# A change to a kernel

A Trainium2 kernel in Tile. Each change is traced through the code before it is run; then its result is given, and at the end why.

## The inputs

From the reference program:

~~~python
D_MODEL = 1024
BATCH = 1
SEQ = 512
DEPTH = 1
D_MIX = D_MODEL
MLSTM_WIDTH = D_MIX // 2
MLSTM_HEADS = 4
MLSTM_HEAD_DIM = MLSTM_WIDTH // MLSTM_HEADS
MLSTM_CHUNK = 64
CONV_WIDTH = 4
POOL_WIDTH = D_MIX - MLSTM_WIDTH
POOL_WINDOWS = (2, 4, 8, 16)
POOL_GROUPS = len(POOL_WINDOWS)
POOL_GROUP_DIM = POOL_WIDTH // POOL_GROUPS
N_IN = 4 * MLSTM_WIDTH + 2 * MLSTM_HEADS + POOL_WIDTH
N_EXPERTS = 32
TOP_K = 4
D_FF = D_MODEL
SWIGLU_LIMIT = 7.0
SWIGLU_ALPHA = 1.702
EXPERT_BLOCK = 128
EPS = 1e-5
kernel_name = "hybrid_mlstm_pool_moe_block"
_drawn_inputs = setup_inputs
def setup_inputs(seed: int = 0) -> dict:
    key = jax.random.key(seed)
    ks = jax.random.split(key, 20)
    f32 = jnp.float32
    L_, D, E, F, H = DEPTH, D_MODEL, N_EXPERTS, D_FF, MLSTM_HEADS
    nrm = lambda k, shape, s: jax.random.normal(k, shape, f32) * s
    x = jax.random.normal(ks[0], (BATCH, SEQ, D), f32)
    norm1_g = 1.0 + nrm(ks[1], (L_, D), 0.02)
    w_in = nrm(ks[2], (L_, D, N_IN), D ** -0.5)
    ig_b = nrm(ks[3], (L_, H), 0.1)
    fg_b = jnp.broadcast_to(jnp.linspace(3.0, 6.0, H, dtype=f32), (L_, H)) + nrm(ks[4], (L_, H), 0.1)
    conv_w = nrm(ks[5], (L_, CONV_WIDTH, 2 * MLSTM_WIDTH), CONV_WIDTH ** -0.5)
    head_norm_g = 1.0 + nrm(ks[6], (L_, MLSTM_WIDTH), 0.02)
    pool_w = nrm(ks[7], (L_, POOL_GROUPS, POOL_GROUP_DIM, POOL_GROUP_DIM), POOL_GROUP_DIM ** -0.5)
    pool_scale = 1.0 + nrm(ks[8], (L_, POOL_WIDTH), 0.02)
    w_out = nrm(ks[9], (L_, D_MIX, D), D_MIX ** -0.5)
    norm2_g = 1.0 + nrm(ks[10], (L_, D), 0.02)
    w_router = nrm(ks[11], (L_, D, E), D ** -0.5)
    b_router = nrm(ks[12], (L_, E), 0.01)
    w_gate = nrm(ks[13], (L_, E, D, F), D ** -0.5)
    b_gate = nrm(ks[14], (L_, E, F), 0.01)
    w_up = nrm(ks[15], (L_, E, D, F), D ** -0.5)
    b_up = nrm(ks[16], (L_, E, F), 0.01)
    w_down = nrm(ks[17], (L_, E, F, D), F ** -0.5)
    b_down = nrm(ks[18], (L_, E, D), 0.01)
    normf_g = 1.0 + nrm(ks[19], (D,), 0.02)
    return {"x": x, "norm1_g": norm1_g, "w_in": w_in, "ig_b": ig_b, "fg_b": fg_b,
            "conv_w": conv_w, "head_norm_g": head_norm_g, "pool_w": pool_w,
            "pool_scale": pool_scale, "w_out": w_out, "norm2_g": norm2_g,
            "w_router": w_router, "b_router": b_router, "w_gate": w_gate,
            "b_gate": b_gate, "w_up": w_up, "b_up": b_up, "w_down": w_down,
            "b_down": b_down, "normf_g": normf_g}
def setup_inputs(seed=0):
    import zlib
    import numpy as np
    out = dict(_drawn_inputs(seed))
    spreads = {}
    factors = {'ig_b': 64.0,
     'head_norm_g': 2.67,
     'b_router': 2.748,
     'b_gate': 25.351,
     'b_up': 26.509,
     'b_down': 24.212,
     'normf_g': 22.781,
     'pool_scale': 2.836}
    for name, (base, spread) in spreads.items():
        noise = np.random.default_rng([zlib.crc32(name.encode()), seed]).standard_normal(out[name].shape)
        drawn = base * np.exp(spread * noise) if base else spread * noise
        out[name] = __import__('jax').numpy.asarray(drawn.astype(out[name].dtype))
    for name, factor in factors.items():
        out[name] = (out[name] * factor).astype(out[name].dtype)
    return out
~~~

## The kernel

This version passes the check below. Parts that the changes do not touch are left out, as marked.

~~~python
from contextlib import ExitStack
import concourse.bass as bass
import concourse.tile as tile
from concourse import mybir
from concourse.masks import make_identity
from concourse._compat import with_exitstack
F32 = mybir.dt.float32
FR = mybir.dt.float32r
BF = mybir.dt.bfloat16
F16 = mybir.dt.float16
I32 = mybir.dt.int32
U32 = mybir.dt.uint32
AF = mybir.ActivationFunctionType
OP = mybir.AluOpType
AX = mybir.AxisListType
PSUM = bass.MemoryType.PSUM
DRAM = bass.MemoryType.DRAM
S, D = 512, 1024
NT = S // 128
NK = D // 128
H, DH = 4, 128
NE = 32
WINDOWS = (2, 4, 8, 16)
EPS = 1e-5
LIMIT = 7.0
ALPHA = 1.702
NB = 4
BIG = 4096
RING = 5
NRAW = 2
YS = 5
WARM = (5, 4, 10)
LN = 0
FIN = "D2 D0 D1 E2 s0 f0 s1 f1 s2 E0 a2 q2 f2 s3 f3 n2 m2 E1 a0 q0 a1 n0 m0 q1 p2 n1 p0 m1 p1 d3 a3 q3 n3 m3 p3"
RD = 2
ENDM = ("PE", "DVE", "Activation", "Pool")
HA = (False, False)
GU_STEPS = {0: 2, 1: 2, 30: 4, 31: 4, NE: 1}
D_STEPS = {NE: 1}
DBG = {}
CA = 2
PB = 2
MAN = ()
ME = (0,)
@with_exitstack
def tile_block(ctx, tc, x, norm1_g, w_in, ig_b, fg_b, conv_w, head_norm_g, pool_w, pool_scale,
               w_out, norm2_g, w_router, b_router, w_gate, b_gate, w_up, b_up, w_down, b_down,
               normf_g, out):
    nc = tc.nc
    pe, act, dve, gp, sp = nc.tensor, nc.scalar, nc.vector, nc.gpsimd, nc.sync
    def dump(name, ap):
        if name in DBG:
            sp.dma_start(DBG[name], ap)
    const = ctx.enter_context(tc.tile_pool(name="const", bufs=1))
    dram = ctx.enter_context(tc.tile_pool(name="dram", bufs=1, space=DRAM))
    h2d = dram.tile([S * 4, 256], F32, name="h2d")
    yd = dram.tile([S * 4, 256], F32, name="yd")
    md = dram.tile([H, S], F32, name="md")
    ident = const.tile([128, 128], F32, name="ident")
    iota_e = const.tile([128, NE], F32, name="iota_e")
    iota_eb = const.tile([128, 128], F16, name="iota_eb")
    tok4 = const.tile([128, NT], F32, name="tok4")
    qbig = const.tile([128, 1], F32, name="qbig")
    def iotas(pool):
        for dst, pattern, base, mult in ((iota_e, [[1, NE]], 0, 0), (iota_eb, [[16, 32], [1, 4]], 0, 0),
                                         (tok4, [[512, NT]], -BIG, 4)):
            i = pool.tile([128, 128], I32, name="iota_i", tag="iota_i", bufs=4)[:, :dst.shape[1]]
            gp.iota(i, pattern=pattern, base=base, channel_multiplier=mult)
            gp.tensor_copy(dst, i)
        i2 = pool.tile([128, 128], I32, name="iota_j", tag="iota_j", bufs=1)[:, :1]
        gp.iota(i2, pattern=[[0, 1]], base=0, channel_multiplier=1)
        dve.tensor_scalar(i2, i2, 5, None, op0=OP.arith_shift_right)
        dve.tensor_scalar(qbig, i2, float(BIG), None, op0=OP.add)
    gates_k = const.tile([128, NT, 4], F32, name="gates_k")
    v8 = const.tile([128, NT, 8], F32, name="v8")
    ebk = const.tile([128, NT, 4], F32, name="ebk")
    sfk = const.tile([128, NT, 4], I32, name="sfk")
    gi = const.tile([128, NE * NB], I32, name="gi")
    gs = const.tile([128, NE * NB], F32, name="gs")
    cnt = const.tile([1, NE + 1], I32, name="cnt")
    nhalf = const.tile([128, 4], F32, name="nhalf")
    gp.memset(nhalf, -0.5)
    nsq = const.tile([128, 4], F32, name="nsq")
    def rstd_of(pool, src, junk, to=None):
        ssq = pool.tile([128, 1], F32, name="ssq", tag="ssq", bufs=2) if to is None else to[:, 0:1]
        act.activation(junk, src, AF.Square, accum_out=ssq)
        r = pool.tile([128, 1], F32, name="rs", tag="rs", bufs=2) if to is None else to[:, 1:2]
        gp.tensor_scalar(r, ssq, 1.0 / D, EPS, op0=OP.mult, op1=OP.add)
        gp.tensor_tensor(r, r, nhalf[:, 0:1], op=OP.pow)
        return r
    wsrc = [w[0].rearrange("e (p c) f -> e p c f", c=8) for w in (w_gate, w_up, w_down)]
    chunks = []
    way = [("gu", 0)]
    for e in range(1, NE):
        way += [("gu", e), ("d", e - 1)] if e < NE - 1 else [("d", e - 1), ("gu", e)]
    way.append(("d", NE - 1))
    for kind, e in way:
        chunks += [(kind, e, i) for i in range(4 if kind == "gu" else 2)]
    slots, W, state, final = [], {}, [0], []
    def load_chunks(n, held=(False, False), rest=None):
        for _ in range(n):
            i = state[0]
            if i >= len(chunks):
                return
            state[0] += 1
            kind, e, j = key = chunks[i]
            pool, tag = slots[i % len(slots)]
            w = W[key] = pool.tile([128, 4, D], F32, name=tag, tag=tag, bufs=1)
            def load(half, w=w, kind=kind, e=e, j=j):
                if held[half]:
                    tc.keep_in_program_order(gp.memset(w[:, 2 * half, 0:1], 0.0))
                c = 2 * j if kind == "gu" else 4 * j + 2 * half
                sp.dma_start(w[:, 2 * half:2 * half + 2], wsrc[half if kind == "gu" else 2][e, :, c:c + 2, :])
            load(0)
            if rest is not None or i == len(chunks) - 1:
                (final if rest is None else rest).append(load)
            else:
                load(1)
    def ring_tile():
        assert state[0] >= len(chunks)
        pool, tag = slots[state[0] % len(slots)]
        state[0] += 1
        return pool.tile([128, 4, D], F32, name=tag, tag=tag, bufs=1)
    def open_pool(name, side):
        return ctx.enter_context(tc.tile_pool(name=name, bufs=1, side=side))
    def open_ring(n, side=None):
        pool = open_pool("ring", side)
        slots.extend((pool, f"wr{i}") for i in range(n))
    wp = open_pool("wp", None)
    g = dict(locals())
    open_ring(RING, "right")
    mixer(tc, nc, ctx, g)
    moe(tc, nc, ctx, g)
    overflow(tc, nc, ctx, g)
def mixer(tc, nc, ctx, g):
    pe, act, dve, gp, sp = nc.tensor, nc.scalar, nc.vector, nc.gpsimd, nc.sync
    const, wp, ident, rstd_of, x, md = (g[k] for k in ("const", "wp", "ident", "rstd_of", "x", "md"))
    w_in, w_out, load_chunks, open_pool = (g[k] for k in ("w_in", "w_out", "load_chunks", "open_pool"))
    cx = ExitStack()
    pp = cx.enter_context(tc.tile_pool(name="mxp", bufs=1, space=PSUM))
    mc = cx.enter_context(tc.tile_pool(name="mc", bufs=1))
    ones_bf = mc.tile([128, 128], BF, name="ones_bf")
    gp.memset(ones_bf, 1.0)
    gp.affine_select(ident, ones_bf, pattern=[[1, 128]], compare_op=OP.is_equal, fill=0.0, base=0,
                     channel_multiplier=-1)
    upper = mc.tile([128, 128], BF, name="upper")
    gp.affine_select(upper, ones_bf, pattern=[[1, 128]], compare_op=OP.is_gt, fill=0.0, base=0,
                     channel_multiplier=-1)
    masks = mc.tile([128, NT, NE], BF, name="masks")
    ci = ExitStack()
    mx = ci.enter_context(tc.tile_pool(name="mx", bufs=1))
    ip = ci.enter_context(tc.tile_pool(name="ip", bufs=1))
    cv = ExitStack()
    av = cv.enter_context(tc.tile_pool(name="av", bufs=1))
    def bank(tag, bufs):
        return pp.tile([128, 512], F32, name=tag, tag=tag, bufs=bufs)
    hhi = ip.tile([128, NK, S], FR, name="hhi")
    hlo = ip.tile([128, NK, S], FR, name="hlo")
    wraw = wp.tile([128, NRAW, D], F32, name="wraw", tag="wraw")
    whi = wp.tile([128, 4, D], FR, name="whi", tag="whi")
    wlo = wp.tile([128, 4, D], FR, name="wlo", tag="wlo")
    hm = wp.tile([128, NT, 512], F32, name="hm", tag="hm")
    turn = {"raw": 0, "split": 0}
    def piece(src, to=None):
        i = turn["raw"] = (turn["raw"] + (to is None)) % NRAW
        rv = (wraw[:, i] if to is None else to).rearrange("p (k n) -> p k n", k=src.shape[1])
        sp.dma_start(rv, src)
        return rv
    def split(rv, low=dve):
        i = turn["split"] = (turn["split"] + 1) % 4
        h3 = whi[:, i].rearrange("p (k n) -> p k n", k=rv.shape[1])
        l3 = wlo[:, i].rearrange("p (k n) -> p k n", k=rv.shape[1])
        act.activation(h3, rv, AF.Copy)
        low.tensor_tensor(l3, rv, h3.bitcast(F32), op=OP.subtract)
        return h3, l3
    def rows_piece(col, i, to=None):
        return piece(w_in[0, i * 256:(i + 1) * 256, col:col + 512].rearrange("(k p) n -> p k n", p=128), to)
    def cols_piece(col):
        return piece(w_in[0, :, col:col + 128].rearrange("(k p) n -> p k n", p=128))
    vs = av.tile([128, NT, H, 130], F32, name="vs")
    n1 = tc.tile_pool(name="n1", bufs=1)
    np_ = n1.__enter__()
    xt = [np_.tile([128, D], F32, name=f"x{t}") for t in range(NT)]
    ldx = lambda t: sp.dma_start(xt[t], x[0, t * 128:(t + 1) * 128, :])
    g1r = np_.tile([1, D], F32, name="g1r")
    sp.dma_start(g1r, g["norm1_g"])
    ones = np_.tile([1, 128], F32, name="ones")
    gp.memset(ones, 1.0)
    ldx(0)
    wv = [rows_piece(1024, 0), rows_piece(1024, 1)]
    ldx(1)
    hm2 = hm.rearrange("p (i t) c -> p i (t c)", i=2)
    wv += [rows_piece(1024, i, hm2[:, i - 2]) for i in (2, 3)]
    ldx(2)
    ldx(3)
    act.activation(g["nsq"], g["nhalf"], AF.Square)
    wg_raw = np_.tile([128, NK, 8], F32, name="wg_raw")
    sp.dma_start(wg_raw, w_in[0, :, 2048:2056].rearrange("(k p) n -> p k n", p=128))
    igb = mx.tile([H, 2], F32, name="igb")
    sp.dma_start(igb[:, 0:1], g["ig_b"].rearrange("l h -> h l"))
    sp.dma_start(igb[:, 1:2], g["fg_b"].rearrange("l h -> h l"))
    prow = np_.tile([128, 128], F32, name="prow")
    gp.memset(prow, 0.0)
    sp.dma_start(prow[0:32, :], g["conv_w"][0].rearrange("w (g p) -> (w g) p", p=128))
    sp.dma_start(prow[32:36, :], g["pool_scale"].rearrange("l (g p) -> (l g) p", p=128))
    sp.dma_start(prow[36:44, :], g["norm2_g"].rearrange("l (g p) -> (l g) p", p=128))
    sp.dma_start(prow[44:48, :], g["head_norm_g"].rearrange("l (g p) -> (l g) p", p=128))
    gp.memset(vs[:, :, :, 128:130], 1.0)
    wg = np_.tile([128, NK, 100], FR, name="wg")
    gp.memset(wg.bitcast(F32), 0.0)
    cT = mx.tile([128, NT, 36], F32, name="cT")
    pcols = mc.tile([128, 48], F32, name="pcols")
    g["iotas"](np_)
    def moving(ws, t, ps, ks=range(NK)):
        sl = slice(t * 128, (t + 1) * 128)
        for k in ks:
            hi, lo = ws[k // 2]
            pe.matmul(ps, hhi[:, k, sl], hi[:, k % 2, :], start=(k == 0), stop=False)
            pe.matmul(ps, hhi[:, k, sl], lo[:, k % 2, :], start=False, stop=False)
            pe.matmul(ps, hlo[:, k, sl], hi[:, k % 2, :], start=False, stop=(k == NK - 1))
    def stationary(w, ps):
        hi, lo = w
        for k in range(NK):
            pe.matmul(ps, hi[:, k, :], hhi[:, k, :], start=(k == 0), stop=False)
            pe.matmul(ps, hi[:, k, :], hlo[:, k, :], start=False, stop=False)
            pe.matmul(ps, lo[:, k, :], hhi[:, k, :], start=False, stop=(k == NK - 1))
    def scale(t):
        junk = np_.tile([128, D], F32, name="junk", tag="junk", bufs=1)
        r = rstd_of(np_, xt[t], junk)
        for half in range(2):
            cs = slice(half * 512, (half + 1) * 512)
            dve.scalar_tensor_tensor(xt[t][:, cs], xt[t][:, cs], r, g1b[half], op0=OP.mult, op1=OP.mult)
    def transpose(t):
        tr = []
        for half in range(2):
            ps = bank("tr", 2)
            for kk in range(4):
                k = half * 4 + kk
                pe.transpose(ps[:, kk * 128:(kk + 1) * 128], xt[t][:, k * 128:(k + 1) * 128], ident)
            tr.append(ps.rearrange("p (k s) -> p k s", k=4))
        return tr
    def evac(t, tr):
        for half in range(2):
            ks, sl = slice(half * 4, half * 4 + 4), slice(t * 128, (t + 1) * 128)
            act.activation(hhi[:, ks, sl], tr[half], AF.Copy)
            dve.tensor_tensor(hlo[:, ks, sl], tr[half], hhi[:, ks, sl].bitcast(F32), op=OP.subtract)
    def store_v(t, ps):
        act.activation(vs[:, t, :, 0:128], ps.rearrange("p (h d) -> p h d", h=H), AF.Copy)
# ... lines 249 to 259 left out
        ps = bank("acc", 3)
# ... lines 261 to 286 left out
    ps = bank("acc", 3)
    for hpart in (hhi, hlo):
        for k in range(NK):
            pe.matmul(ps[:100], wg[:, k, :], hpart[:, k, :], start=(hpart is hhi and k == 0),
                      stop=(hpart is hlo and k == NK - 1))
    n1.__exit__(None, None, None)
    at_ctx = ExitStack()
    at = at_ctx.enter_context(tc.tile_pool(name="at", bufs=1))
    ig, z, y, u = (hm[0:H, j, :] for j in range(4))
    r, m = (at.tile([128, S], F32, name=n, tag="mb", bufs=2)[0:H] for n in "rm")
    cm = at.tile([36, S], F32, name="cm")
    gp.memset(cm, 0.0)
    c = cm[0:H, :]
    with tc.high_priority():
# ... lines 301 to 316 left out
        dve.tensor_tensor_scan(m, c, c, 0.0, op0=OP.max, op1=OP.max)
        sp.dma_start(md, m)
        dve.tensor_tensor(f, f, m, op=OP.add)
        act.activation(cm[32:36, :], f, AF.Exp, scale=-1.0)
    def columns():
        ps = bank("ms", 2)
        for t in range(NT):
            pe.transpose(ps[:, t * 36:(t + 1) * 36], cm[:, t * 128:(t + 1) * 128], ident[:36, :36])
        dve.tensor_copy(cT.rearrange("p t c -> p (t c)"), ps[:, :NT * 36])
    offs = [0, 512, 896, 1152]
    def warm(n, ps):
        for _ in range(n):
            pe.matmul(ps, ones_bf, ones_bf[:, None, :].to_broadcast([128, 4, 128]), start=True, stop=True)
    def conv(half, h):
        w = split(cols_piece(half * 512 + h * 128))
        ps = bank("acc", 3)
        stationary(w, ps)
        cw = lambda tap: pcols[:, tap * 8 + half * 4 + h:tap * 8 + half * 4 + h + 1]
        a = at.tile([128, S], F32, name="ca", tag="ca", bufs=CA)
        act.activation(a, ps, AF.Copy, scale=cw(3))
        for back in range(1, 4):
            dve.scalar_tensor_tensor(a[:, back:], ps[:, :S - back], cw(3 - back), a[:, back:], op0=OP.mult, op1=OP.add)
        sg = at.tile([128, S], F32, name=f"qk{half}", tag=f"qk{half}", bufs=2)
# ... lines 340 to 345 left out
    def decay(h):
        mb = at.tile([128, S], F32, name="mb", tag="mb", bufs=2)
        act.dma_start(mb, md[h].partition_broadcast(128))
        P = at.tile([128, 1280], F32, name="P", tag="P", bufs=PB)
        for j in range(NT):
            w = P[:, offs[j]:offs[j] + S - 128 * j]
            act.activation(w, mb[:, j * 128:], AF.Exp, bias=cT[:, j, h:h + 1], scale=-1.0)
            gp.affine_select(w[:, :128], w[:, :128], pattern=[[1, 128]], compare_op=OP.is_ge,
                             fill=0.0, base=0, channel_multiplier=-1)
        return P
    def scores(qT, kT, P):
        last = bank("sc", 1)
        for j in range(NT):
            n = S - 128 * j
            ps = bank("tr", 2) if j < 2 else last[:, (j - 2) * 256:]
            pe.matmul(ps[:, :n], kT[:, j * 128:(j + 1) * 128], qT[:, j * 128:], start=True, stop=True)
            if j < 2:
                dve.tensor_tensor(P[:, offs[j]:offs[j] + n], ps[:, :n], P[:, offs[j]:offs[j] + n], op=OP.mult)
        dve.tensor_tensor(P[:, offs[2]:], last[:, :384], P[:, offs[2]:], op=OP.mult)
    def values(h, P):
        st = at.tile([128, NT, 6], F32, name="st", tag="st", bufs=2)
        mv = at.tile([128, NT, 2], F32, name="mv", tag="mv", bufs=2)
        den = at.tile([128, NT], F32, name="den", tag="den", bufs=2)
        pvs = []
        for tp in range(2):
# ... lines 371 to 373 left out
            for t2 in range(2):
                t = tp * 2 + t2
                for j in range(t + 1):
                    c0 = offs[j] + (t - j) * 128
                    pe.matmul(pv[:, t2, :129], P[:, c0:c0 + 128], vs[:, j, h, :129], start=(j == 0), stop=(j == t))
            for t2 in range(2):
                dve.bn_stats(st[:, tp * 2 + t2, :], pv[:, t2, :128])
                dve.bn_aggr(mv[:, tp * 2 + t2, :], st[:, tp * 2 + t2, :])
            dve.tensor_copy(den[:, tp * 2:tp * 2 + 2], pv[:, :, 128])
        r = at.tile([128, NT], F32, name="rr", tag="rr", bufs=2)
        sc = at.tile([128, NT], F32, name="sc", tag="sc", bufs=2)
        nb = at.tile([128, NT], F32, name="nb", tag="nb", bufs=2)
# ... lines 386 to 399 left out
    def ogate(t):
        if t == 0:
            ops["w"] = [split(rows_piece(1536, i)) for i in range(4)]
        ops[t] = bank("acc", 3) if t < 3 else bank("sc", 1)
        moving(ops["w"], t, ops[t])
# ... lines 405 to 431 left out
    ym = yp.tile([128, 8, S], F32, name="ym", tag="ym")
    po_ctx = ExitStack()
    po = po_ctx.enter_context(tc.tile_pool(name="po", bufs=1))
    plw = po.tile([128, 4, 128], F32, name="plw")
    act.dma_start(plw, g["pool_w"][0].rearrange("g c d -> c g d"))
    rc = po.tile([128, 16], F32, name="rc")
    rci = po.tile([128, 16], I32, name="rci")
# ... lines 439 to 441 left out
    def gate_sigmoid(t):
        og = ym[:, 4 + t, :]
        act.activation(og, ops[t], AF.Sigmoid)
        dve.tensor_tensor(hm[:, t, :], og, hm[:, t, :], op=OP.mult)
    def gate_out(t):
        sl = slice(t * 128, (t + 1) * 128)
        ps = bank("tr", 2)
        for h in range(H):
            pe.transpose(ps[:, h * 128:(h + 1) * 128], hm[:, t, h * 128:(h + 1) * 128], ident)
        act.activation(ym[:, 0:4, sl], ps.rearrange("p (h s) -> p h s", h=H), AF.Copy)
    def pool_in(i):
        wn = WINDOWS[i]
        w = split(cols_piece(2056 + i * 128))
        ps = bank("tr", 2) if i == 3 else bank("acc", 3)
        stationary(w, ps)
        up = po.tile([128, 16 + S], F32, name="up", tag="up", bufs=1)
# ... lines 458 to 460 left out
        while sh < wn:
            nx = po.tile([128, 16 + S], F32, name="pw", tag="pw", bufs=2)
# ... lines 463 to 468 left out
        e = po.tile([128, 16], F32, name="pe_", tag="pe_", bufs=2)
# ... lines 470 to 472 left out
    def pool_out(i, pl):
        ps = bank("ms", 2)
        pe.matmul(ps, plw[:, i, :], pl, start=True, stop=True)
        act.activation(ym[:, 4 + i, :], ps, AF.Copy)
# ... lines 477 to 491 left out
    rp = cx.enter_context(tc.tile_pool(name="op", bufs=1, side="right"))
    xr = {}
    def residual(t):
        xr[t] = rp.tile([128, D], F32, name="xr", tag="xr", bufs=2)
        sp.dma_start(xr[t], x[0, t * 128:(t + 1) * 128, :])
    g2b = rp.tile([128, D], F32, name="g2b")
    brb = rp.tile([128, NE], F32, name="brb")
    wr = rp.tile([128, NK, NE], F32, name="wr")
    def early():
        sp.dma_start(g2b, g["norm2_g"][0].partition_broadcast(128))
        sp.dma_start(wr, g["w_router"][0].rearrange("(k p) e -> p k e", p=128))
        sp.dma_start(brb, g["b_router"][0].partition_broadcast(128))
        gp.tensor_tensor(wr, wr, pcols[:, 36:44, None].to_broadcast([128, NK, NE]), op=OP.mult)
    v8, ebk, sfk, gi, cnt, iota_e, iota_eb, tok4, qbig = (
        g[k] for k in ("v8", "ebk", "sfk", "gi", "cnt", "iota_e", "iota_eb", "tok4", "qbig"))
    lists = bank("ms", 2)
    R = {t: {} for t in range(NT)}
    small = lambda t: bank("ms", 2) if t < 2 else bank("acc", 3)
    def add(t, nh):
        o, x1 = R[t], xr[t]
        if nh == 0:
            o["ms"] = rp.tile([128, 2], F32, name="ms", tag="msq", bufs=2)
        cs = slice(nh * 512, (nh + 1) * 512)
        dve.tensor_tensor(x1[:, cs], x1[:, cs], o["acc"][nh], op=OP.add)
        act.activation(o["acc"][nh], x1[:, cs], AF.Square, scale=D ** -0.5, accum_out=o["ms"][:, nh:nh + 1])
    def turn_(t, nh):
        o, x1 = R[t], xr[t]
        hT = o["hT", nh] = (rp.tile([128, 4, 128], F32, name="hT", tag="hT", bufs=1) if t < 3 else
                            xgt[:, 2 * nh:2 * nh + 2].rearrange("p a (b c) -> p (a b) c", c=128))
        ps = bank("tr", 2)
        for kk in range(4):
            k = nh * 4 + kk
            pe.transpose(ps[:, kk * 128:(kk + 1) * 128], x1[:, k * 128:(k + 1) * 128], ident)
        act.activation(hT, ps.rearrange("p (k s) -> p k s", k=4), AF.Copy)
    rows = lambda d, t: d[t * 512:(t + 1) * 512, :].rearrange("(p j) w -> p (j w)", j=4)
    def rstd(t):
        o = R[t]
        r = o["r"] = rp.tile([128, 1], F32, name="r", tag="r", bufs=2)
        gp.tensor_scalar(r, o["ms"][:, 0:1], o["ms"][:, 1:2], EPS, op0=OP.add, op1=OP.add)
        gp.tensor_tensor(r, r, g["nhalf"][:, 0:1], op=OP.pow)
    def weigh(t, js, whole=False):
        ic = lambda z, j: z[:, j * 256:(j + 1) * 256].rearrange("p (i c) -> p i c", c=8)
        if 0 in js:
            R[t]["h2"] = rp.tile([128, 4, 8, 32], F32, name="h2", tag="h2", bufs=2)
        for j in js:
            hv = R[t]["h2"][:, j].rearrange("p c i -> p i c")
            if whole:
                dve.scalar_tensor_tensor(hv, ic(xr[t], j), R[t]["r"], ic(g2b, j), op0=OP.mult, op1=OP.mult)
            else:
                gp.tensor_tensor(hv, ic(xr[t], j), ic(g2b, j), op=OP.mult)
    def norm(t):
        h2 = R[t]["h2"].rearrange("p j c i -> p (j c i)")
        act.activation(h2, h2, AF.Copy, scale=R[t]["r"])
    def store_x(t):
        act.dma_start(rows(g["yd"], t), xr[t])
    def store_h(t):
        act.dma_start(rows(g["h2d"], t), R[t]["h2"].rearrange("p j c i -> p (j c i)"))
    def logits(t, ks):
        o = R[t]
        if 0 in ks:
            o["lg"] = small(t)[:, :NE]
        for k in ks:
            pe.matmul(o["lg"], o["hT", k // 4][:, k % 4, :], wr[:, k, :], start=(k == 0), stop=(k == NK - 1))
    def best(t, fill=None):
        o, fill = R[t], fill or (lambda: None)
        lg = rp.tile([128, NE], F32, name="lg", tag="lg", bufs=2)
# ... lines 558 to 562 left out
        i8 = rp.tile([128, 8], U32, name="i8", tag="i8", bufs=2)
# ... lines 564 to 566 left out
        o["oh"] = rp.tile([128, 4, NE], F32, name="oh", tag="oh", bufs=2)
# ... lines 568 to 570 left out
    def count(t):
        o = R[t]
        o["rank"] = small(t)[:, :NE]
        pe.matmul(o["rank"], upper, masks[:, t, :], start=True, stop=(t == 0))
        for tb in range(t):
            pe.matmul(o["rank"], ones_bf, masks[:, tb, :], start=False, stop=(tb == t - 1))
    def place(t):
        o = R[t]
        dve.tensor_tensor(o["oh"], o["oh"], o["rank"][:, None, :].to_broadcast([128, 4, NE]), op=OP.mult)
        rk, bi = (rp.tile([128, 4], I32, name=n, tag=n, bufs=2) for n in ("rk", "bi"))
# ... lines 581 to 585 left out
        o["s"] = rp.tile([128, 4, 32], F16, name="ohs", tag="ohs", bufs=2)
        o["e"] = rp.tile([128, 4, 128], F16, name="rh", tag="rh", bufs=1)
        dve.tensor_tensor(o["s"], iota_e[:, None, :].to_broadcast([128, 4, 32]),
                          sfk[:, t, :, None].to_broadcast([128, 4, 32]), op=OP.is_equal)
    def mark(t, k):
        dve.tensor_scalar(R[t]["e"][:, k, :], iota_eb, ebk[:, t, k:k + 1], tok4[:, t:t + 1],
                          op0=OP.is_equal, op1=OP.mult)
    def enlist(t):
        o = R[t]
        for k in range(4):
            for q in range(4):
                pe.matmul(lists[q * 32:(q + 1) * 32, :128], o["s"][:, k, :], o["e"][:, k, :],
                          start=(t == 0 and k == 0), stop=(t == NT - 1 and k == 3))
    def wpiece(k):
        return split(piece(w_out[0, k * 128:(k + 1) * 128, :].rearrange("(k p) n -> p k n", k=1)))
    yst = wp.tile([128, 4, 2, 256], FR, name="yst", tag="hm")
    yst = [yst[:, i] for i in range(4)] + [rp.tile([128, 2, 256], FR, name=f"ys{i}") for i in range(YS - 4)]
    turn["y"] = 0
    def ysplit(k, t0):
        i = turn["y"] = (turn["y"] + 1) % YS
        hi, lo = yst[i][:, 0], yst[i][:, 1]
        y = ym[:, k, t0 * 128:t0 * 128 + 256]
        col = pcols[:, 44 + k:45 + k] if k < 4 else pcols[:, 28 + k:29 + k]
        act.activation(hi, y, AF.Copy, scale=col)
        dve.scalar_tensor_tensor(lo, y, col, hi.bitcast(F32), op0=OP.mult, op1=OP.subtract)
        return hi, lo
    def project(w, y, k, t, ps, halves=(0, 1)):
        hi, lo = (z[:, 0, :] for z in w)
        yhi, ylo = (z[:, t % 2 * 128:t % 2 * 128 + 128] for z in y)
        for nh in halves:
            cs = slice(nh * 512, (nh + 1) * 512)
            pe.matmul(ps[nh], yhi, hi[:, cs], start=(k == first), stop=False)
            pe.matmul(ps[nh], yhi, lo[:, cs], start=False, stop=False)
            pe.matmul(ps[nh], ylo, hi[:, cs], start=False, stop=(k == last))
    ws, ys = {}, {}
    orders = {0: (0, 1, 2, 3, 7, 6, 5, 4), 2: (7, 6, 5, 4, 0, 1, 2, 3)}
    for t0, korder in orders.items():
# ... lines 623 to 625 left out
        ps = {t0: [bank("acc", 3), bank("acc", 3)], t0 + 1: [bank("acc", 3), bank("sc", 1)]}
        held = korder[4:] if t0 == 0 else korder[6:]
        for k in korder[:8 - len(held)]:
            if k not in ws:
                ws[k] = wpiece(k)
            if k not in ys:
                ys[k] = ysplit(k, t0)
            for t in (t0, t0 + 1):
                project(ws[k], ys[k], k, t, ps[t])
        if t0 == 0:
            early()
        ws = {k: wpiece(k) for k in held}
        ys = {k: ysplit(k, t0) for k in held}
        if t0 == 0:
            load_chunks(1)
        def proj(t, nh):
            for k in held:
                project(ws[k], ys[k], k, t, ps[t], (nh,))
        for t in ps:
            R[t]["acc"] = ps[t]
        if t0 == 0:
# ... lines 647 to 663 left out
                enlist(t)
            ys = {}
    load_chunks(1, held=HA)
    xgt = g["xgt"] = wp.tile([128, 8, 256], F32, name="xgt", tag="wraw")
    for i, name in enumerate(("b_gate", "b_up", "b_down")):
        act.dma_start(xgt[:, 4 + i], g[name][0].rearrange("e (q n) -> (e q) n", q=4))
    g["order"] = ExitStack()
    g["order"].enter_context(man("PE", "DVE", "Activation", "Pool"))
    proj(2, 0)
    add(2, 0)
    proj(2, 1)
    add(2, 1)
    rstd(2)
    turn_(2, 0)
    store_x(2)
    proj(3, 0)
    logits(2, range(4))
    turn_(2, 1)
    weigh(2, range(4), True)
    store_h(2)
    add(3, 0)
    weigh(3, (0, 1))
    proj(3, 1)
    turn_(3, 0)
    logits(2, range(4, 8))
    add(3, 1)
    weigh(3, (2,))
    rstd(3)
    weigh(3, (3,))
    best(2)
    turn_(3, 1)
    logits(3, range(4))
    count(2)
    place(2)
    logits(3, range(4, 8))
    wb = bank("tr", 2)
    warm(WARM[0], wb)
    norm(3)
    store_h(3)
    store_x(3)
    marks = iter([lambda k=k: mark(2, k) for k in range(4)])
    best(3, lambda: next(marks)())
    count(3)
    enlist(2)
    warm(WARM[1], wb)
    gp.memset(xgt[:, 0:NB], 0.0)
    place(3)
    pc = bank("ms", 2)
    for t in range(NT):
        pe.matmul(pc[0:1, :NE], ones_bf[:, 0:1], masks[:, t, :], start=(t == 0), stop=(t == NT - 1))
    for k in range(4):
        mark(3, k)
    enlist(3)
    warm(WARM[2], wb)
    g["rest"] = []
    load_chunks(1, held=(False, True), rest=g["rest"])
    par = g["par"] = wp.tile([128, 2, 768], FR, name="par", tag="hm")
    braw = xgt[:, 4:7].rearrange("p i n -> p (i n)")
    act.activation(par[:, 0], braw, AF.Copy)
    gp.tensor_tensor(par[:, 1], braw, par[:, 0].bitcast(F32), op=OP.subtract)
    dve.tensor_scalar(gi, lists[:, :128], qbig, None, op0=OP.add)
    dve.tensor_copy(cnt[:, :NE], pc[0:1, :NE])
    dve.tensor_reduce(cnt[:, NE:NE + 1], pc[0:1, :NE], axis=AX.X, op=OP.max)
    cx.close()
def moe(tc, nc, ctx, g):
    pe, act, dve, gp, sp = nc.tensor, nc.scalar, nc.vector, nc.gpsimd, nc.sync
    const, ident = (g[k] for k in ("const", "ident"))
    gi, gs, cnt, h2d, yd, sfk, ebk, gates_k, v8, iota_e, iota_eb = (
        g[k] for k in ("gi", "gs", "cnt", "h2d", "yd", "sfk", "ebk", "gates_k", "v8", "iota_e", "iota_eb"))
    W, load_chunks, rstd_of, nhalf, out = (g[k] for k in ("W", "load_chunks", "rstd_of", "nhalf", "out"))
    par = g["par"]
    xgt = g["xgt"]
    xg = [xgt[:, b] for b in range(NB)]
    with tc.tile_pool(name="mo", bufs=1) as mo, tc.tile_pool(name="mop", bufs=1, space=PSUM) as pp:
        gub = [pp.tile([128, 512], F32, name=f"gub{b}") for b in range(NB)]
        db = [pp.tile([128, 512], F32, name=f"db{b}") for b in range(2)] + gub[2:]
        gb = pp.tile([128, 512], F32, name="gb")
        yb = pp.tile([128, 512], F32, name="yb")[:, :256]
        gbs = mo.tile([128, 512], F32, name="gbs")
        ybs = xgt[:, 5]
        XT, AT, GR, SEL = {}, {}, {}, {}
        scat = []
        def gather_block(e, b):
            return gp.indirect_dma_start(out=xg[b], out_offset=None, in_=h2d,
                                         in_offset=bass.IndirectOffsetOnAxis(
                                             ap=gi[:, e * NB + b:e * NB + b + 1], axis=0),
                                         bounds_check=S * 4 - 1, oob_is_err=False)
        def gather(e, between=None):
            gather_block(e, 0)
            i = gather_block(e, 1)
            if between:
                between()
            with tc.issue_after(i.ins):
                GR[e] = gp.value_load(cnt[0:1, e:e + 1], min_val=0, max_val=S)
            with tc.If(GR[e] > 64):
                gather_block(e, 2)
                with tc.If(GR[e] > 96):
                    gather_block(e, 3)
            if e == 0:
                g["rest"][0](1)
        def select(e):
            SEL[e] = mo.tile([128, 128], FR, name="sel", tag="sel", bufs=2)
            act.activation(SEL[e].rearrange("p (q i) -> p q i", q=4),
                           ident[:, 4 * e:4 * e + 4, None].to_broadcast([128, 4, 32]), AF.Copy)
        def xpose(e):
            XT[e] = []
            for b in range(NB):
                t = mo.tile([128, 256], F32, name=f"xt{b}", tag=f"xt{b}", bufs=2) if b < 3 else xgt[:, 4]
                i = dve.transpose(t, xg[b])
                if b:
                    tc.keep_in_program_order(i)
                XT[e].append(t)
        def each(e, mm, steps):
            for i in range(steps):
                cs = range(8 * i // steps, 8 * (i + 1) // steps)
                if e == NE - 1 and i == steps - 1:
                    for b in (2, 0, 1, 3):
                        some(e, mm, b, cs)
                    continue
                mm(e, (0, 1), cs)
                with tc.If(CR[e] > 64):
                    mm(e, (2,), cs)
                    with tc.If(CR[e] > 96):
                        mm(e, (3,), cs)
        def some(e, mm, b, cs):
            with tc.If(CR[e] > 32 * b) if b > 1 else ExitStack():
                mm(e, (b,), cs)
        def bias(e, ps, c0, c1, alone=True):
            with tc.issue_after(last[0]) if last and alone else ExitStack():
                for part in range(2):
                    i = pe.matmul(ps, SEL[e], par[:, part, c0:c1], start=(part == 0), stop=(part == 1 and alone))
            if not last:
                last[:] = [i.ins]
        def gu_mm(e, blocks, cs):
            for c in cs:
                w = W["gu", e, c // 2].rearrange("p (g c) f -> p g c f", g=2)
                for b in blocks:
                    for q in range(4):
                        i = pe.matmul(gub[b][q * 32:(q + 1) * 32, :], XT[e][b][:, c * 32:(c + 1) * 32],
                                  w[:, :, c % 2, q * 256:(q + 1) * 256], start=(c == 0), stop=(c == 7))
                    if b == 1:
                        last[:] = [i.ins]
        def act_blocks(e):
            ts, sgs = {}, {}
            def bound(b):
                t = ts[b] = mo.tile([128, 512], F32, name="t", tag="t", bufs=4)
                dve.tensor_tensor(t, gub[b], gbs, op=OP.add)
                dve.tensor_scalar(t[:, 0:256], t[:, 0:256], LIMIT, None, op0=OP.min)
                sg = sgs[b] = mo.tile([128, 256], F32, name="sg", tag="sy", bufs=6)
                act.activation(sg, t[:, 0:256], AF.Sigmoid, scale=ALPHA)
                dve.tensor_scalar(t[:, 256:], t[:, 256:], LIMIT, -LIMIT, op0=OP.min, op1=OP.max)
            def product(b):
                swiglu(dve, ts[b], sgs[b])
                AT[e, b] = (mo.tile([128, 256], F32, name=f"at{b}", tag=f"at{b}", bufs=2) if b < 3
                            else xgt[:, 6 + e % 2])
                dve.transpose(AT[e, b].rearrange("p (c s) -> p c s", c=8), sgs[b].rearrange("p (i c) -> p c i", c=8))
            if e < NE - 1:
                for b in (2, 3, 0, 1):
                    bound(b)
                for b in (2, 3, 0, 1):
                    product(b)
            else:
                bound(2)
                bound(0)
                product(2)
                bound(1)
                product(0)
                bound(3)
                product(1)
                product(3)
        def d_mm(e, blocks, cs):
            if e == NE - 1 and 0 in cs:
                for b in blocks:
                    bias(e, db[b][:, :256], 512, 768, False)
            for c in cs:
                w = W["d", e, c // 4]
                for b in blocks:
                    for q in range(4):
                        i = pe.matmul(db[b][q * 32:(q + 1) * 32, :256],
                                  AT[e, b][:, c * 32:(c + 1) * 32], w[:, c % 4, q * 256:(q + 1) * 256],
                                  start=(c == 0 and e < NE - 1), stop=(c == 7))
                    if b == 1:
                        last[:] = [i.ins]
        def y_block(e, b):
            y = mo.tile([128, 256], F32, name="y", tag="sy", bufs=6)
            if e < NE - 1:
                dve.tensor_tensor(y, db[b][:, :256], ybs, op=OP.add)
            dve.tensor_scalar(y, y if e < NE - 1 else db[b][:, :256], gs[:, e * NB + b:e * NB + b + 1], None,
                              op0=OP.mult)
            return y
        def softmax():
            nv = mo.tile([128, NT], F32, name="nv")
            sm = mo.tile([128, NT], F32, name="sm")
            dve.tensor_scalar(nv, v8[:, :, 0], -1.0, None, op0=OP.mult)
            for t in range(NT):
                act.activation(gates_k[:, t, :], v8[:, t, 0:4], AF.Exp, bias=nv[:, t:t + 1], accum_out=sm[:, t:t + 1])
            dve.reciprocal(sm, sm)
            dve.tensor_tensor(gates_k, gates_k, sm[:, :, None].to_broadcast([128, NT, 4]), op=OP.mult)
            ps = yb[:, :128]
            for t in range(NT):
                o = mo.tile([128, 4, 32], F32, name="o32", tag="t", bufs=4)
                r = mo.tile([128, 4, 128], F32, name="r32", tag="t", bufs=4)
                dve.tensor_tensor(o, iota_e[:, None, :].to_broadcast([128, 4, 32]),
                                  sfk[:, t, :, None].to_broadcast([128, 4, 32]), op=OP.is_equal)
                for k in range(4):
                    dve.tensor_scalar(r[:, k, :], iota_eb, ebk[:, t, k:k + 1], gates_k[:, t, k:k + 1],
                                      op0=OP.is_equal, op1=OP.mult)
                    for q in range(4):
                        pe.matmul(ps[q * 32:(q + 1) * 32, :], o[:, k, :], r[:, k, :], start=(t == 0 and k == 0),
                                  stop=(t == NT - 1 and k == 3))
            dve.tensor_copy(gs, ps)
        def scatter_block(e, b, y):
            i = gp.indirect_dma_start(out=yd, out_offset=bass.IndirectOffsetOnAxis(
                ap=gi[:, e * NB + b:e * NB + b + 1], axis=0), in_=y, in_offset=None,
                bounds_check=S * 4 - 1, oob_is_err=False, compute_op=OP.add)
            for o in scat[4 * e:]:
                tc.declare_no_dep(i.ins, o.ins, reason="an expert's tokens differ")
            scat.append(i)
        def for_blocks(e, f):
            f(0)
            f(1)
            with tc.If(GR[e] > 64):
                f(2)
                with tc.If(GR[e] > 96):
                    f(3)
        def finish_early():
            a, t2 = g["ring_tile"](), g["ring_tile"]()
            t2 = t2.rearrange("p a b -> p (a b)")
            nfb, nfq, yg, junk = t2[:, 0:1024], t2[:, 1024:1280], t2[:, 1280:2304], t2[:, 2304:3328]
            nf = g["normf_g"]
            act.dma_start(nfb, nf.partition_broadcast(128))
            for q in range(4):
                act.dma_start(nfq[q * 32:(q + 1) * 32, :], nf[q * 256:(q + 1) * 256].partition_broadcast(32))
            gp.memset(yg, 0.0)
            quarters, qi = t2[:, 3328:3456], t2[:, 3456:3584].bitcast(I32)
            gp.iota(qi, pattern=[[1, 128]], base=128, channel_multiplier=-1)
            dve.tensor_scalar(qi, qi, 31, None, op0=OP.bitwise_and)
            dve.tensor_scalar(quarters, qi, 0.0, None, op0=OP.is_equal)
            e = NE - 1
            def fetch(b):
                gp.indirect_dma_start(out=yg[:, b * 256:(b + 1) * 256], out_offset=None, in_=yd,
                                      in_offset=bass.IndirectOffsetOnAxis(ap=gi[:, e * NB + b:e * NB + b + 1], axis=0),
                                      bounds_check=S * 4 - 1, oob_is_err=False)
            for_blocks(e, fetch)
            for t in range(NT):
                if t == RD:
                    g["final"][0](1)
                read(a, t)
            if RD == NT:
                g["final"][0](1)
            return dict(a=a, nfb=nfb, yg=yg, nfq=nfq, junk=junk, quarters=quarters, sums=t2[:, 3584:3600])
        def read(a, t):
            sp.dma_start(a[:, t], yd[t * 512:(t + 1) * 512, :].rearrange("(p j) w -> p (j w)", j=4))
        def scale(a, junk, sums, t):
            RS[t] = rstd_of(None, a[:, t], junk, sums[:, 2 * t:2 * t + 2])
        def result(a, nfb, t):
            dve.scalar_tensor_tensor(a[:, t], a[:, t], RS[t], nfb, op0=OP.mult, op1=OP.mult)
        RS = {}
        g["read"] = read
        g["scale"], g["result"] = scale, result
        def finish(a, nfb, yg, nfq, junk, quarters, sums):
            e = NE - 1
            orows = out[0].rearrange("t (q n) -> (t q) n", q=4)
            def put(b):
                i = gp.indirect_dma_start(out=orows, out_offset=bass.IndirectOffsetOnAxis(
                    ap=gi[:, e * NB + b:e * NB + b + 1], axis=0), in_=zs[b], in_offset=None,
                    bounds_check=S * 4 - 1, oob_is_err=False)
                for o in puts:
                    tc.declare_no_dep(i.ins, o.ins, reason="an expert's tokens differ")
                puts.append(i)
            def store(t):
                result(a, nfb, t)
                sp.dma_start(out[0, t * 128:(t + 1) * 128, :], a[:, t])
            zs, puts = [yg[:, b * 256:(b + 1) * 256] for b in range(NB)], []
            def add(b):
                dve.scalar_tensor_tensor(zs[b], db[b][:, :256], gs[:, e * NB + b:e * NB + b + 1], zs[b], op0=OP.mult, op1=OP.add)
                act.activation(junk[:, :256], zs[b], AF.Square, accum_out=sums[:, 2 * b:2 * b + 1])
            def sumq(b):
                pe.matmul(yb[:, b:b + 1], quarters, sums[:, 2 * b:2 * b + 1], start=True, stop=True)
            def norm(b):
                r = sums[:, 2 * b + 1:2 * b + 2]
                dve.tensor_scalar(r, yb[:, b:b + 1], 1.0 / D, EPS, op0=OP.mult, op1=OP.add)
                gp.tensor_tensor(r, r, nhalf[:, 0:1], op=OP.pow)
            def mul(b):
                r = sums[:, 2 * b + 1:2 * b + 2]
                dve.scalar_tensor_tensor(zs[b], zs[b], r, nfq, op0=OP.mult, op1=OP.mult)
            def final_put(b):
                with tc.If(GR[e] > 32 * b) if b > 1 else ExitStack():
                    put(b)
            todo = dict(s=lambda t: scale(a, junk, sums[:, 8:], t), f=store, a=add, q=sumq, n=norm, m=mul, p=final_put,
                        d=lambda b: some(e, d_mm, b, range(8)), D=lambda b: some(e, d_mm, b, range(4)),
                        E=lambda b: some(e, d_mm, b, range(4, 8)))
# ... lines 956 to 960 left out
        def begin():
            for ps in gub[2:]:
                dve.memset(ps, 0.0)
        select(0)
        gather(0, begin)
        load_chunks(1, held=(True, True))
        bias(0, gb, 0, 512)
        act.activation(gbs, gb, AF.Copy)
        xpose(0)
        g["order"].close()
        final = {}
        for kind, e in g["way"]:
            if kind == "gu":
                with tc.issue_after(last[0]):
                    CR[e] = pe.value_load(cnt[0:1, e:e + 1], min_val=0, max_val=S)
# ... lines 976 to 987 left out
                act_blocks(e)
                continue
            if e < NE - 1:
                bias(e, yb, 512, 768)
# ... lines 992 to 1008 left out
def overflow(tc, nc, ctx, g):
    pe, act, dve, gp, sp = nc.tensor, nc.scalar, nc.vector, nc.gpsimd, nc.sync
    cnt, h2d, yd, sfk, ebk, iota_e, tok4, qbig, gates_k = (
        g[k] for k in ("cnt", "h2d", "yd", "sfk", "ebk", "iota_e", "tok4", "qbig", "gates_k"))
    wg, wu, wd = (g[k][0].rearrange("e (p c) f -> p e c f", c=8) for k in ("w_gate", "w_up", "w_down"))
    with tc.If(g["most"] > 32 * NB):
        with tc.tile_pool(name="ov", bufs=1) as ov, tc.tile_pool(name="ovp", bufs=1, space=PSUM) as pp:
            nblk = ov.tile([1, NE], I32, name="nblk")
            dve.tensor_scalar(nblk, cnt[:, :NE], 31.0, None, op0=OP.add)
            dve.tensor_scalar(nblk, nblk, 5, None, op0=OP.arith_shift_right)
            ids_i = ov.tile([128, 2, D], F32, name="w", tag="w", bufs=2)[:, 0, :NE * 16].bitcast(I32)
            ids = ov.tile([128, NE * 16], F32, name="ids")
            gp.iota(ids_i, pattern=[[1, NE * 16]], base=0, channel_multiplier=0)
            gp.tensor_copy(ids, ids_i)
            sff = ov.tile([128, NT, 4], F32, name="sff")
            gp.tensor_copy(sff, sfk)
            vals = ov.tile([128, NT * 4, 2], F32, name="vals")
# ... lines 1026 to 1028 left out
            with tc.For_i(0, NE, 1) as e:
                n_e = nc.values_load(nblk[0:1, bass.ds(e, 1)], min_val=0, max_val=16)
                with tc.For_i(NB, n_e, 1) as b:
                    eq = ov.tile([128, NT * 4], F32, name="eq")
                    dve.tensor_scalar(eq, ebk.rearrange("p t k -> p (t k)"), ids[:, bass.ds(e * 16 + b, 1)], None,
                                      op0=OP.is_equal)
                    rh = ov.tile([128, NT * 4, 2], F32, name="rh")
                    dve.tensor_tensor(rh, vals, eq[:, :, None].to_broadcast([128, NT * 4, 2]), op=OP.mult)
                    pl = pp.tile([128, 2], F32, name="pl")
                    for i in range(NT * 4):
                        oh = ov.tile([128, 32], F32, name="oh", tag="oh", bufs=2)
# ... lines 1040 to 1042 left out
                    gx = ov.tile([128, 1], I32, name="gx")
                    gc = ov.tile([128, 1], F32, name="gc")
                    dve.tensor_scalar(gx, pl[:, 0:1], qbig, None, op0=OP.add)
                    dve.tensor_copy(gc, pl[:, 1:2])
                    xg = ov.tile([128, 256], F32, name="xg")
                    gp.memset(xg, 0.0)
                    gp.indirect_dma_start(out=xg, out_offset=None, in_=h2d,
                                          in_offset=bass.IndirectOffsetOnAxis(ap=gx, axis=0),
                                          bounds_check=S * 4 - 1, oob_is_err=False)
                    xt = ov.tile([128, 256], F32, name="xt")
                    dve.transpose(xt, xg)
                    bias = ov.tile([128, 3, 256], F32, name="bias")
# ... lines 1055 to 1058 left out
                    ps = pp.tile([128, 512], F32, name="ps")
                    for c in range(8):
                        w = ov.tile([128, 2, D], F32, name="w", tag="w", bufs=2)
                        for j, src in enumerate((wg, wu)):
                            sp.dma_start(w[:, j, :], src[:, bass.ds(e, 1), c, :].rearrange("p e f -> p (e f)"))
                        for q in range(4):
                            pe.matmul(ps[q * 32:(q + 1) * 32, :], xt[:, c * 32:(c + 1) * 32],
                                      w[:, :, q * 256:(q + 1) * 256], start=(c == 0), stop=(c == 7))
                    t = ov.tile([128, 512], F32, name="t")
                    sg = ov.tile([128, 256], F32, name="sg")
                    at = ov.tile([128, 256], F32, name="at")
# ... lines 1070 to 1075 left out
                    p2 = pp.tile([128, 256], F32, name="p2")
                    for c in range(8):
                        w = ov.tile([128, 2, D], F32, name="w", tag="w", bufs=2)
                        sp.dma_start(w[:, 0, :], wd[:, bass.ds(e, 1), c, :].rearrange("p e f -> p (e f)"))
                        for q in range(4):
                            pe.matmul(p2[q * 32:(q + 1) * 32, :], at[:, c * 32:(c + 1) * 32],
                                      w[:, 0, q * 256:(q + 1) * 256], start=(c == 0), stop=(c == 7))
                    y = ov.tile([128, 256], F32, name="y")
                    dve.tensor_tensor(y, p2, bias[:, 2, :], op=OP.add)
                    dve.tensor_scalar(y, y, gc, None, op0=OP.mult)
                    gp.indirect_dma_start(out=yd, out_offset=bass.IndirectOffsetOnAxis(ap=gx, axis=0), in_=y,
                                          in_offset=None, bounds_check=S * 4 - 1, oob_is_err=False, compute_op=OP.add)
        with tc.tile_pool(name="cb", bufs=1) as cb:
            nfb = cb.tile([128, D], F32, name="nfb")
            act.dma_start(nfb, g["normf_g"].partition_broadcast(128))
            a = cb.tile([128, NT, D], F32, name="a")
            junk = cb.tile([128, D], F32, name="junk")
            sums = cb.tile([128, 2 * NT], F32, name="sums")
            for t in range(NT):
                g["read"](a, t)
            for t in range(NT):
                g["scale"](a, junk, sums, t)
                g["result"](a, nfb, t)
                sp.dma_start(g["out"][0, t * 128:(t + 1) * 128, :], a[:, t])
def swiglu(dve, t, sg):
    dve.tensor_tensor(sg, sg, t[:, 0:256], op=OP.mult)
    dve.scalar_tensor_tensor(sg, t[:, 256:], 1.0, sg, op0=OP.add, op1=OP.mult)
_INS = ["x", "norm1_g", "w_in", "ig_b", "fg_b", "conv_w", "head_norm_g", "pool_w", "pool_scale", "w_out",
        "norm2_g", "w_router", "b_router", "w_gate", "b_gate", "w_up", "b_up", "w_down", "b_down", "normf_g"]
_OUTS = [((1, 512, 1024), "float32")]
def kernel(**inputs):
# ... lines 1107 to 1110 left out
    from concourse.bass_utils import run_bass_kernel_spmd as _run
    nc = _bacc.Bacc("TRN2", target_bir_lowering=False, num_devices=1)
    arrays, args = {}, []
    for name in _INS:
        a = _np.ascontiguousarray(inputs[name])
        arrays[f"in_{name}_dram"] = a
        args.append(nc.dram_tensor(f"in_{name}_dram", a.shape, _mybir.dt.from_np(a.dtype), kind="ExternalInput").ap())
    for i, (shape, dtype) in enumerate(_OUTS):
        dt = _mybir.dt.from_np(_np.dtype(dtype))
        args.append(nc.dram_tensor(f"out_{i}_dram", shape, dt, kind="ExternalOutput").ap())
    with _tile.TileContext(nc) as tc:
        tile_block(tc, *args)
    r = _run(nc, [arrays], core_ids=[0])
    got = tuple(r.results[0][f"out_{i}_dram"] for i in range(len(_OUTS)))
    return got[0]
~~~

## The check

Each version is built for the chip and then run in the instruction-level simulator with its race detector on. The run must end, and the outputs must be finite and agree with the reference within bounds. A version can fail by a data race, a semaphore race, a deadlock, NaN or inf, wrong values, a read of memory that it has not written, or a refusal by the build. The simulator fills memory that was never written with NaN and refuses most reads of bytes that still belong to an earlier tile. Tile gives a tile its slot at its first write; tiles of one tag take their slots in the order in which the code first writes them, while other ready work may be reordered; a deadlock over slots is found when the kernel is built.

## Change 1, to the kernel above

~~~diff
--- before.py
+++ after.py
@@ -791,7 +791,7 @@
         def bias(e, ps, c0, c1, alone=True):
             with tc.issue_after(last[0]) if last and alone else ExitStack():
                 for part in range(2):
-                    i = pe.matmul(ps, SEL[e], par[:, part, c0:c1], start=(part == 0), stop=(part == 1 and alone))
+                    pe.matmul(ps, SEL[e][0:64], par[0:64, part, c0:c1], start=(part == 0), stop=False); i = pe.matmul(ps, SEL[e][64:128], par[64:128, part, c0:c1], start=False, stop=(part == 1 and alone))
             if not last:
                 last[:] = [i.ins]
         def gu_mm(e, blocks, cs):
~~~

### Trace

1. The diff has one hunk, in `bias`. The single matmul per `part` over all 128 contraction rows becomes two: one on `SEL[e][0:64]` with `par[0:64, part, c0:c1]`, one on `SEL[e][64:128]` with `par[64:128, part, c0:c1]`. Both write the same `ps`. The first takes `start=(part == 0)`, the second takes `start=False` and the old `stop`, and `i` names the second. Touched: tag `sel`, `par`, PSUM tiles `gb`, `yb`, `db[b]`, and `last`. No tile is added, so space is unchanged.

2. Is the sum the same? `SEL[e]` is [128, 128], written by `select` from `ident[:, 4 * e:4 * e + 4, None]` broadcast, so row p, column (q, i) is 1 where p = 4e+q. `par` is [128, 2, 768], row (e q), written whole by `act.activation(par[:, 0], braw, AF.Copy)` and `gp.tensor_tensor(par[:, 1], ...)`. For e=0 the ones lie in rows 0..3; for e=15 in rows 60..63; for e=16 in rows 64..67; for e=31 in rows 124..127. The other half adds zeros times finite biases. Rows 0..63 plus rows 64..127 give the full contraction, and every byte read is written beforehand.

3. Flags for `bias(0, gb, 0, 512)`:
 - m0: part 0, rows 0:64, start true.
 - m1: part 0, rows 64:128, accumulates.
 - m2: part 1, rows 0:64, accumulates.
 - m3: part 1, rows 64:128, stop true.
 The Trainium skill, "PSUM — Partial Sum Buffer", states that a first matmul clears the written-bits of the bank on the quadrants it writes and sets them for its columns. m0 has M=128 and 512 columns, so m1..m3 find set bits and add. Executed one after another, the value is right.

4. Are the operands legal? Both start at partition 0 in m0 and m2, and both at partition 64 in m1 and m3. The Trainium skill, "TensorE: Matmul & The Clock Gate", states that the row of the tile position follows the start partition of `lhsT` and `rhs`, at 0/32/64/96, and the column follows the output's start. Starts 0 and 64 with K=64 fit, the output starts at partition 0, and 512 fp32 columns fill one bank exactly. The dtype FR is that of both tiles. No stated rule is broken at build.

5. The same rule places the matmuls: m0 and m2 sit at row tile 0, m1 and m3 at row tile 64. All four write `gb`, one bank, partitions 0..127, columns 0..511. That page also says matmuls in distinct row groups run concurrently, starting a few nanoseconds apart. They start and complete in program order, but their write streams overlap in time. Does anything make m1 wait for the completion of m0?

6. The four matmuls are adjacent on TensorE with no other engine's instruction between them. `tc.issue_after(last[0])` adds only a no-sync ordering edge to an earlier instruction, and on the first call `last` is empty, so `ExitStack()` is used. Tile gives two TensorE instructions on one bank queue order only, which suffices except across row tiles. The Trainium skill, "PSUM — Partial Sum Buffer", states that different row tiles may not access one bank at the same time, that software must synchronize them, and that two such writes into one bank and quadrant raise the collision error at four or more fp32 columns. Here there are 512 columns. No printed line puts a semaphore between m0 and m1, so the pair is an unordered PSUM bank conflict.

7. Is it reached on every schedule? `bias(0, gb, 0, 512)` stands in `moe` outside any `tc.If`, after `select(0)` and `gather(0, begin)`. The pairs m0/m1, m1/m2 and m2/m3 each cross row tiles, whatever the routing data.

8. Later calls repeat the pattern. `bias(e, yb, 512, 768)` for e=0..30 writes 256 columns of the `yb` bank. For e=31, `bias(e, db[b][:, :256], 512, 768, False)` ends on row tile 64 with no stop, and the `d_mm` matmuls accumulate with `start` false onto bits set by its first matmul. The gate/up bias calls for later experts fall in lines that are left out; the finding does not rest on them.

9. `last[:] = [i.ins]` now names m3, still the final matmul of the group, so the `issue_after` edges keep their meaning. The reader `act.activation(gbs, gb, AF.Copy)` is on another engine and is made to wait on the tile's writers. No wait was removed and no slot order changed, which leaves no deadlock.

10. The arithmetic, flags, operands and reads hold. The one fault is the pair of writes from row tiles 0 and 64 into the bank of `gb`, certain at the first `bias` call and ahead of any wrong value it could cause. The forecast is a data race reported as a PSUM bank conflict between m0 and m1.

Verdict before the run: it fails with a data race (chance of passing: 8 in 100).

### Result

The version failed with a data race.

~~~text
PsumBankConflict: PSUM bank conflict (core 0): PE WRITE(gb_2002) and the earlier PE WRITE(gb_2002) both use PSUM bank 6, partitions 0-31, and nothing orders them: the earlier instruction is PE instruction #1062 and engine PE is only synchronized with PE instructions through #1061. PSUM collision: two Tensor Engine matmuls from different row tiles (stationary operands at SBUF partitions 0 and 64, tiling mode 64x128) write the same PSUM bank quadrant (partitions 0-127 and 0-127) without ordering. The PE array runs different row tiles of one tiling mode concurrently; on trn2 this is NRT error 1004 (PSUM_COLLISION) at 4 or more fp32 columns per matmul and silently wrong sums at 1-2 columns.
Prior Instruction I-2039 :  PE Matmult wait:S[Activation_49]>=158 out=[dt.float32@gb_2002_set:[[512, 128], [1, 512]]] in=[dt.float32r@par_1981_set:[[1536, 64], [1, 512]], dt.float32r@sel_2005_set:[[128, 64], [1, 128]]] start_tensor_calc=True stop_tensor_calc=False tile_size=(64, 128) tile_position=(0, 0) 
Current Instruction I-2040 :  PE Matmult out=[dt.float32@gb_2002_set:[[512, 128], [1, 512]]] in=[dt.float32r@par_1981_set+98304:[[1536, 64], [1, 512]], dt.float32r@sel_2005_set+8192:[[128, 64], [1, 128]]] start_tensor_calc=False stop_tensor_calc=False tile_size=(64, 128) tile_position=(64, 0) 
~~~

## Trying a fix

Steps 5 to 7 found this: #1062 is m0 at row tile 0, the current instruction is m1 at row tile 64, both into `gb_2002`, bank 6. Each group needs one row tile. The ones of `SEL[e]` fill rows 4e to 4e+3, inside one half, so that half suffices.

~~~diff
--- before.py
+++ after.py
@@ -792,5 +792,6 @@
             with tc.issue_after(last[0]) if last and alone else ExitStack():
                 for part in range(2):
-                    pe.matmul(ps, SEL[e][0:64], par[0:64, part, c0:c1], start=(part == 0), stop=False); i = pe.matmul(ps, SEL[e][64:128], par[64:128, part, c0:c1], start=False, stop=(part == 1 and alone))
+                    half = slice(e // 16 * 64, e // 16 * 64 + 64)
+                    i = pe.matmul(ps, SEL[e][half], par[half, part, c0:c1], start=(part == 0), stop=(part == 1 and alone))
             if not last:
                 last[:] = [i.ins]
~~~

Both parts of a call now use one 64-row tile, so no pair inside a group crosses row tiles; the dropped half added only zeros. Experts 15 and 16 use different tiles of one bank, but the reader of the bias lies between them. For expert 31, `d_mm` follows in the same `db` bank with 128 contraction rows. That is another tiling mode, which the message does not name as a conflict; it is the main remaining risk. Chance of passing: 88 in 100.

The patched version passed the check.

The run confirms the patch, not run on a chip. It cures the fault and adds no order. It gives up the half of each contraction that added only zeros. "Each group needs one row tile" is too strong: expert 31's group goes on in `d_mm` over 128 rows, and passed. That "the reader of the bias lies between them" for experts 15 and 16 is likely, a guess at left-out lines.

## Why change 1 failed

The deciding rule is in the Trainium skill, "PSUM — Partial Sum Buffer": different row tiles may not write one bank and quadrant at the same time, and software must keep them apart. Queue order does not, and the second matmul carries no wait. In the original kernel each bias matmul spanned all 128 rows, so its two parts were not different row tiles and queue order sufficed. A chip would be harmed too: at 4 or more columns the collision gives error 1004 (not run on a chip).

The trace in hindsight. Steps 4 to 6 decided it, and they hold: starts 0 and 64 give two row tiles, both write the bank of `gb`, and no semaphore lies between them. The failing run also shows that the build accepts the 64-row operands of step 4. It stopped at the first pair, so it did not test the pairs m1/m2 and m2/m3 of step 7 or the later calls of step 8. The patched version keeps those calls, with both parts of a call on one row tile, and its run found no conflict. Step 2's placement of the ones in a single half is what makes this possible. Step 8 noted the left-out gate/up calls without resting on them.

To carry over. When a matmul is split along its contraction rows into operand slices that start at different partitions, check whether the pieces write the same PSUM bank and quadrant in one tiling mode: they are then different row tiles of that mode, and TensorE queue order alone does not keep their writes apart.
